# Adaptive-modulation weight streaming in finer pieces: eight pieces a chunk over four buffers, with the load schedule, chunk 11's place and the vector engine's steps retimed

A Trainium2 kernel in raw Bass, reviewed for correctness before it was run.

## The reference

~~~python
import math
import jax, jax.numpy as jnp
from jax import lax
import numpy as np
D_MODEL = 2048
BATCH = 1
SEQ = 128
DEPTH = 1
DEC_BATCH = 1
DEC_SEQ = 256
PAST_LEN = 128
GRID_W = 64
D_MIX = D_MODEL
GLA_WIDTH = D_MIX // 2
GLA_HEADS = 4
GLA_DV = GLA_WIDTH // GLA_HEADS
GLA_DK = GLA_DV // 2
GLA_KDIM = GLA_HEADS * GLA_DK
GLA_RANK = 16
GLA_TAU = 16.0
GLA_CHUNK = 64
HY_WIDTH = D_MIX - GLA_WIDTH
HY_ORDER = 2
HY_SHORT = 3
HY_BANDS = 16
HY_PE_DIM = 1 + 2 * HY_BANDS
HY_FILTER_HIDDEN = 64
HY_TARGET = 1e-2
HY_FAST_PCT = 0.3
HY_SLOW_PCT = 1.5
N_GROUPS = 4
EXP_PER_GROUP = 4
N_EXPERTS = N_GROUPS * EXP_PER_GROUP
TOP_K_IN_GROUP = 2
D_EXPERT = D_MODEL // 4
N_IN_COLS = 2 * GLA_KDIM + 2 * GLA_WIDTH + 2 * GLA_RANK + (HY_ORDER + 1) * HY_WIDTH
EPS = 1e-6
kernel_name = 'hybrid_gla_hyena_hmoe_diffusion_step'
def _rmsnorm(x, g):
    xf = x.astype(jnp.float32)
    y = xf * lax.rsqrt(jnp.mean(xf * xf, axis=-1, keepdims=True) + EPS)
    return (y * g.astype(jnp.float32)).astype(x.dtype)
def _gla_chunked(q, k, v, log_a, s0):
    B, L, H, DK = q.shape
    DV = v.shape[-1]
    C = GLA_CHUNK
    NC = L // C
    q = q.reshape(B, NC, C, H, DK)
    k = k.reshape(B, NC, C, H, DK)
    v = v.reshape(B, NC, C, H, DV)
    b = jnp.cumsum(log_a.reshape(B, NC, C, H, DK), axis=2)
    b_last = b[:, :, -1]
    q_t = q * jnp.exp(b)
    k_t = k * jnp.exp(-b)
    mask = jnp.tril(jnp.ones((C, C), dtype=bool))
    att = jnp.einsum('bnihk,bnjhk->bnhij', q_t, k_t)
    att = jnp.where(mask, att, 0.0)
    o_intra = jnp.einsum('bnhij,bnjhv->bnihv', att, v)
    k_s = k * jnp.exp(b_last[:, :, None] - b)
    upd = jnp.einsum('bnjhk,bnjhv->bnhkv', k_s, v)
    decay = jnp.exp(b_last)
    def step(S, inp):
        d, u = inp
        return d[..., None] * S + u, S
    s_final, s_in = lax.scan(step, s0, (jnp.moveaxis(decay, 1, 0), jnp.moveaxis(upd, 1, 0)))
    s_in = jnp.moveaxis(s_in, 0, 1)
    o_inter = jnp.einsum('bnihk,bnhkv->bnihv', q_t, s_in)
    return (o_intra + o_inter).reshape(B, L, H, DV), s_final
def _short_conv(u, w, b, n_seg):
    B, L, C = u.shape
    seg = L // n_seg
    pad = HY_SHORT // 2
    us = jnp.pad(u.reshape(B, n_seg, seg, C), ((0, 0), (0, 0), (pad, pad), (0, 0)))
    y = sum(us[:, :, j:j + seg] * w[j] for j in range(HY_SHORT)) + b
    return y.reshape(B, L, C)
def _hyena_filters(L, w1, b1, w2, b2, w3, freq):
    f32 = jnp.float32
    t = jnp.arange(L, dtype=f32)
    t01 = t / max(L - 1, 1)
    ang = 2.0 * math.pi * t / L
    bands = jnp.linspace(1e-4, HY_BANDS - 1, HY_BANDS, dtype=f32)
    pe = jnp.concatenate([t01[:, None], jnp.cos(ang[:, None] * bands), -jnp.sin(ang[:, None] * bands)], axis=-1)
    fr = freq.astype(f32)
    hdn = jnp.sin(fr * (pe @ w1.astype(f32) + b1.astype(f32)))
    hdn = jnp.sin(fr * (hdn @ w2.astype(f32) + b2.astype(f32)))
    filt = (hdn @ w3.astype(f32)).reshape(L, 2, HY_ORDER, HY_WIDTH)
    deltas = jnp.abs(jnp.linspace(math.log(HY_TARGET) / HY_SLOW_PCT, math.log(HY_TARGET) / HY_FAST_PCT, HY_WIDTH, dtype=f32))
    filt = filt * jnp.exp(-t01[:, None] * deltas)[:, None, None, :]
    filt = filt / jnp.sum(jnp.abs(filt), axis=(0, 1), keepdims=True)
    full = jnp.concatenate([filt[:, 0], jnp.zeros((1, HY_ORDER, HY_WIDTH), f32), jnp.flip(filt[1:, 1], axis=0)], axis=0)
    return jnp.fft.rfft(full, axis=0)
def _mixer(h, s0_f, s0_b, n_seg, l, p):
    B, L, _ = h.shape
    f32 = jnp.float32
    proj = h @ p['w_in'][l]
    sizes = (GLA_KDIM, GLA_KDIM, GLA_WIDTH, GLA_WIDTH, GLA_RANK, GLA_RANK, (HY_ORDER + 1) * HY_WIDTH)
    q, k, v, g, lr_f, lr_b, u_hy = jnp.split(proj, np.cumsum(sizes)[:-1].tolist(), axis=-1)
    q = q.astype(f32).reshape(B, L, GLA_HEADS, GLA_DK) * (GLA_DK ** -0.5)
    k = k.astype(f32).reshape(B, L, GLA_HEADS, GLA_DK)
    v = v.astype(f32).reshape(B, L, GLA_HEADS, GLA_DV)
    la_f = jax.nn.log_sigmoid((lr_f @ p['w_dec_f'][l] + p['b_dec_f'][l]).astype(f32)).reshape(B, L, GLA_HEADS, GLA_DK) / GLA_TAU
    la_b = jax.nn.log_sigmoid((lr_b @ p['w_dec_b'][l] + p['b_dec_b'][l]).astype(f32)).reshape(B, L, GLA_HEADS, GLA_DK) / GLA_TAU
    o_f, s_f = _gla_chunked(q, k, v, la_f, s0_f.astype(f32))
    o_b, s_b = _gla_chunked(jnp.flip(q, 1), jnp.flip(k, 1), jnp.flip(v, 1), jnp.flip(la_b, 1), s0_b.astype(f32))
    o = _rmsnorm(o_f + jnp.flip(o_b, 1), p['g_gla'][l]).reshape(B, L, GLA_WIDTH)
    y_gla = (o * jax.nn.silu(g.astype(f32))).astype(h.dtype)
    u_hy = _short_conv(u_hy, p['hy_conv_w'][l], p['hy_conv_b'][l], n_seg)
    parts = jnp.split(u_hy.astype(f32), HY_ORDER + 1, axis=-1)
    filt_f = _hyena_filters(L, p['hy_w1'][l], p['hy_b1'][l], p['hy_w2'][l], p['hy_b2'][l], p['hy_w3'][l], p['hy_freq'][l])
    z = parts[0]
    for n in range(HY_ORDER):
        conv = jnp.fft.irfft(jnp.fft.rfft(z, n=2 * L, axis=1) * filt_f[None, :, n], n=2 * L, axis=1)[:, :L]
        z = parts[n + 1] * (conv + p['hy_bias'][l, n].astype(f32) * z)
    y_hy = _rmsnorm(z, p['g_hy'][l]).astype(h.dtype)
    y = jnp.concatenate([y_gla, y_hy], axis=-1) @ p['w_out'][l]
    return y, s_f, s_b
def _moe(h, l, p):
    B, L, D = h.shape
    f32 = jnp.float32
    t = h.reshape(B * L, D)
    lg = (t @ p['w_router_grp'][l] + p['b_router_grp'][l]).astype(f32)
    pg = jax.nn.softmax(lg, axis=-1)
    grp = jnp.argmax(lg, axis=-1)
    p_grp = jnp.take_along_axis(pg, grp[:, None], axis=1)[:, 0]
    le = (t @ p['w_router_exp'][l] + p['b_router_exp'][l]).astype(f32).reshape(-1, N_GROUPS, EXP_PER_GROUP)
    le_sel = jnp.take_along_axis(le, grp[:, None, None], axis=1)[:, 0]
    top_v, top_i = lax.top_k(jax.nn.softmax(le_sel, axis=-1), TOP_K_IN_GROUP)
    top_v = top_v / jnp.sum(top_v, axis=-1, keepdims=True)
    ids = grp[:, None] * EXP_PER_GROUP + top_i
    gates = jnp.sum(jax.nn.one_hot(ids, N_EXPERTS, dtype=f32) * (p_grp[:, None] * top_v)[..., None], axis=1)
    out = jnp.zeros((B * L, D), f32)
    for e in range(N_EXPERTS):
        he = jax.nn.silu(t @ p['w_exp_gate'][l, e]) * (t @ p['w_exp_up'][l, e])
        out = out + gates[:, e:e + 1] * (he @ p['w_exp_down'][l, e]).astype(f32)
    return out.reshape(B, L, D).astype(h.dtype)
def _layer(x, cond, s0_f, s0_b, n_seg, l, p):
    mod = jax.nn.silu(cond) @ p['w_ada'][l] + p['b_ada'][l]
    sh1, sc1, gt1, sh2, sc2, gt2 = jnp.split(mod[:, None, :], 6, axis=-1)
    h = _rmsnorm(x, p['g_pre_mix'][l]) * (1.0 + sc1) + sh1
    y, s_f, s_b = _mixer(h, s0_f, s0_b, n_seg, l, p)
    x = x + gt1 * _rmsnorm(y, p['g_post_mix'][l])
    h = _rmsnorm(x, p['g_pre_ffn'][l]) * (1.0 + sc2) + sh2
    y = _moe(h, l, p)
    x = x + gt2 * _rmsnorm(y, p['g_post_ffn'][l])
    return x, s_f, s_b
def setup_inputs(seed: int = 0) -> dict:
    key = jax.random.key(seed)
    ks = iter(jax.random.split(key, 48))
    def nrm(shape, scale):
        return jax.random.normal(next(ks), shape, jnp.float32) * scale
    def gain(shape):
        return 1.0 + nrm(shape, 0.05)
    D = D_MODEL
    return {
        'x_prompt': nrm((BATCH, SEQ, D), 1.0),
        'x_sample': nrm((DEC_BATCH, DEC_SEQ, D), 1.0),
        'c': nrm((DEC_BATCH, D), 1.0),
        'state_gla_fwd': nrm((DEC_BATCH, DEPTH, GLA_HEADS, GLA_DK, GLA_DV), 1.0),
        'state_gla_bwd': nrm((DEC_BATCH, DEPTH, GLA_HEADS, GLA_DK, GLA_DV), 1.0),
        'c_ctx': nrm((D,), 1.0),
        'w_ada': nrm((DEPTH, D, 6 * D), 0.5 * D ** -0.5),
        'b_ada': nrm((DEPTH, 6 * D), 0.02),
        'g_pre_mix': gain((DEPTH, D)),
        'g_post_mix': gain((DEPTH, D)),
        'g_pre_ffn': gain((DEPTH, D)),
        'g_post_ffn': gain((DEPTH, D)),
        'w_in': nrm((DEPTH, D, N_IN_COLS), D ** -0.5),
        'w_dec_f': nrm((DEPTH, GLA_RANK, GLA_KDIM), GLA_RANK ** -0.5),
        'b_dec_f': nrm((DEPTH, GLA_KDIM), 0.1),
        'w_dec_b': nrm((DEPTH, GLA_RANK, GLA_KDIM), GLA_RANK ** -0.5),
        'b_dec_b': nrm((DEPTH, GLA_KDIM), 0.1),
        'g_gla': gain((DEPTH, GLA_DV)),
        'hy_conv_w': nrm((DEPTH, HY_SHORT, (HY_ORDER + 1) * HY_WIDTH), HY_SHORT ** -0.5),
        'hy_conv_b': nrm((DEPTH, (HY_ORDER + 1) * HY_WIDTH), 0.02),
        'hy_w1': nrm((DEPTH, HY_PE_DIM, HY_FILTER_HIDDEN), HY_PE_DIM ** -0.5),
        'hy_b1': nrm((DEPTH, HY_FILTER_HIDDEN), 0.1),
        'hy_w2': nrm((DEPTH, HY_FILTER_HIDDEN, HY_FILTER_HIDDEN), HY_FILTER_HIDDEN ** -0.5),
        'hy_b2': nrm((DEPTH, HY_FILTER_HIDDEN), 0.1),
        'hy_w3': nrm((DEPTH, HY_FILTER_HIDDEN, 2 * HY_ORDER * HY_WIDTH), HY_FILTER_HIDDEN ** -0.5),
        'hy_freq': gain((DEPTH, HY_FILTER_HIDDEN)),
        'hy_bias': nrm((DEPTH, HY_ORDER, HY_WIDTH), 0.1),
        'g_hy': gain((DEPTH, HY_WIDTH)),
        'w_out': nrm((DEPTH, D_MIX, D), D_MIX ** -0.5),
        'w_router_grp': nrm((DEPTH, D, N_GROUPS), D ** -0.5),
        'b_router_grp': nrm((DEPTH, N_GROUPS), 0.01),
        'w_router_exp': nrm((DEPTH, D, N_EXPERTS), D ** -0.5),
        'b_router_exp': nrm((DEPTH, N_EXPERTS), 0.01),
        'w_exp_gate': nrm((DEPTH, N_EXPERTS, D, D_EXPERT), D ** -0.5),
        'w_exp_up': nrm((DEPTH, N_EXPERTS, D, D_EXPERT), D ** -0.5),
        'w_exp_down': nrm((DEPTH, N_EXPERTS, D_EXPERT, D), D_EXPERT ** -0.5),
    }
def reference(x_prompt, x_sample, c, state_gla_fwd, state_gla_bwd, c_ctx, w_ada, b_ada,
              g_pre_mix, g_post_mix, g_pre_ffn, g_post_ffn, w_in, w_dec_f, b_dec_f, w_dec_b, b_dec_b,
              g_gla, hy_conv_w, hy_conv_b, hy_w1, hy_b1, hy_w2, hy_b2, hy_w3, hy_freq, hy_bias, g_hy,
              w_out, w_router_grp, b_router_grp, w_router_exp, b_router_exp, w_exp_gate, w_exp_up, w_exp_down):
    p = dict(w_ada=w_ada, b_ada=b_ada, g_pre_mix=g_pre_mix, g_post_mix=g_post_mix, g_pre_ffn=g_pre_ffn,
             g_post_ffn=g_post_ffn, w_in=w_in, w_dec_f=w_dec_f, b_dec_f=b_dec_f, w_dec_b=w_dec_b, b_dec_b=b_dec_b,
             g_gla=g_gla, hy_conv_w=hy_conv_w, hy_conv_b=hy_conv_b, hy_w1=hy_w1, hy_b1=hy_b1, hy_w2=hy_w2,
             hy_b2=hy_b2, hy_w3=hy_w3, hy_freq=hy_freq, hy_bias=hy_bias, g_hy=g_hy, w_out=w_out,
             w_router_grp=w_router_grp, b_router_grp=b_router_grp, w_router_exp=w_router_exp,
             b_router_exp=b_router_exp, w_exp_gate=w_exp_gate, w_exp_up=w_exp_up, w_exp_down=w_exp_down)
    rows = x_sample.shape[1] // GRID_W
    zero_state = jnp.zeros((x_prompt.shape[0], GLA_HEADS, GLA_DK, GLA_DV), jnp.float32)
    y_p = x_prompt
    y_s = x_sample
    new_f = []
    new_b = []
    for l in range(DEPTH):
        y_p, s_f, s_b = _layer(y_p, c_ctx[None, :], zero_state, zero_state, 1, l, p)
        new_f.append(s_f.astype(x_prompt.dtype))
        new_b.append(s_b.astype(x_prompt.dtype))
        y_s, _, _ = _layer(y_s, c, state_gla_fwd[:, l], state_gla_bwd[:, l], rows, l, p)
    new_state_gla_fwd = jnp.stack(new_f, axis=1)
    new_state_gla_bwd = jnp.stack(new_b, axis=1)
    return (y_p, y_s, new_state_gla_fwd, new_state_gla_bwd)
_drawn_inputs = setup_inputs
def setup_inputs(seed=0):
    import zlib
    import numpy as np
    out = dict(_drawn_inputs(seed))
    spreads = {}
    factors = {'state_gla_fwd': 8.0, 'g_post_ffn': 4.256}
    for name, (base, spread) in spreads.items():
        noise = np.random.default_rng([zlib.crc32(name.encode()), seed]).standard_normal(out[name].shape)
        drawn = base * np.exp(spread * noise) if base else spread * noise
        out[name] = __import__('jax').numpy.asarray(drawn.astype(out[name].dtype))
    for name, factor in factors.items():
        out[name] = (out[name] * factor).astype(out[name].dtype)
    return out
~~~

## The kernel before

This version passed the check below.

Parts that the change does not touch are left out, as marked.

~~~python
import math
from contextlib import ExitStack
import numpy as np
import concourse.bass as bass
from concourse import mybir
F32 = mybir.dt.float32
I32 = mybir.dt.int32
ALU = mybir.AluOpType
ACT = mybir.ActivationFunctionType
AX = mybir.AxisListType
P = 128
D = 2048
KT = D // P
SEQ, DEC = 128, 256
NT = (SEQ + DEC) // P
TOK = NT * P
COND = [0, 1, 1]
HEADS, DK, DV, CHUNK = 4, 128, 256, 64
NCH = TOK // CHUNK
RANK = 16
TAU = 16.0
HYW = 1024
HALF = HYW // 2
BANDS, HID = 16, 64
PE_DIM = 1 + 2 * BANDS
NG, EPG = 4, 4
NE = NG * EPG
DE = 512
EPS = 1e-6
NCOL = 512
COL_Q, COL_K, COL_V, COL_G = 0, 512, 1024, 2048
COL_LR, COL_HY = 3072, 3104
SLOT = 4096
RING = 3
BLK = 64
MAXB = NE + (2 * TOK - 2) // BLK
Y_ROWS = (NE - 1) * BLK + 3 * DEC
ORDER = (1, 2, 0)
MAGIC = 1.5 * 2.0 ** 23
TWO_PI_HI = 6.28125
TWO_PI_LO = 2 * math.pi - TWO_PI_HI
PI_SAFE = 3.1415925
TILES = [[0], [1, 2]]
NROW = 6
COS, SIN, COS_ODD, SIN_ODD, BACK = 0, 1, 2, 3, 4
NTAB = 10
def shape_constants():
# ... lines 48 to 60 left out
    base = np.concatenate([ident, tri, sel.reshape(P, 2 * P), total, np.tile(rows, (P, 1)), tokens], 1).astype(np.float32)
# ... lines 62 to 83 left out
N_ROWS = BLK + MAXB + 2 + TOK // BLK + MAXB + 1
class Engine:
# ... lines 86 to 92 left out
    def sync(self):
        self.e.wait_ge(*self.last)
ARENA = 26112
MIX = 6144
AT_ARENA = RING * SLOT
AT_HT = AT_ARENA + ARENA
AT_MOD = AT_HT + KT * TOK
AT_GAIN = AT_MOD + 6 * NCOL
MEM = AT_GAIN + 4 * NCOL
MOE_SLOTS = [0, SLOT, 2 * SLOT, 20480, 30720, 12288, 16384, 34816, 38912]
LOADS_A_EXPERT = 6
def build(nc, T):
    ctx = ExitStack()
    with ctx:
        def sb(name, shape, dt=F32):
            return ctx.enter_context(nc.sbuf_tensor("s_" + name, shape, dt))
        sems = {}
        def S(name):
            if name not in sems:
                sems[name] = ctx.enter_context(nc.semaphore(name))
# ... lines 113 to 146 left out
        ps = ctx.enter_context(nc.psum_tensor("ps", [P, 8, NCOL], F32))
        def region(start, *shape, rows=P):
            n = int(np.prod(shape))
            assert start + n <= ARENA, (start, n)
# ... lines 151 to 190 left out
        biasr = region(25600, HALF)
        def at(start, *shape, rows=P):
            v = mem[0:rows, start:start + int(np.prod(shape))]
            names = "abc"[:len(shape)]
# ... lines 195 to 218 left out
        def weights(e, j):
            i = (LOADS_A_EXPERT * e + j) % len(MOE_SLOTS)
            return mem[:, MOE_SLOTS[i]:MOE_SLOTS[i] + SLOT].rearrange("p (k n) -> p k n", k=8 if j < 4 else 2)
        hgT = at(43008, KT, BLK)
        heT = at(43008 + KT * BLK, 4, BLK)
        hg = at(AT_MOD, D, rows=BLK)
        first_x = at(AT_MOD, D // 2)
        he = at(AT_MOD + D, DE, rows=BLK)
        sg = at(AT_GAIN + 512, DE, rows=BLK)
        ysl = at(AT_GAIN + 1024, 2, NCOL)
        yga_at = [MOE_SLOTS[i] + o for i in (6, 7, 8) for o in (0, D)]
        yga = [[at(yga_at[2 * t + r], D) for r in range(2)] for t in range(NT)]
        gate_sb = [at(MOE_SLOTS[0] + c * D, 4, NCOL) for c in range(2)]
        ysq = at(MOE_SLOTS[1], 4, NCOL)
        h_dram = nc.dram_tensor("h_rows", [TOK, D], F32).ap()
        y_dram = nc.dram_tensor("y_slots", [Y_ROWS + 1, D], F32).ap()
        gate_dram = nc.dram_tensor("gate_rows", [2, D], F32).ap()
# ... lines 236 to 238 left out
        def nth_read(reader, key):
            names = used[uses[key][0]]
            return sum(reader in uses[k][1] for k in names[:uses[key][2]])
        def wait_read(eng, reader, key):
            eng.wait_ge(S(f"free_{reader}{uses[key][0]}"), nth_read(reader, key))
        def take(pe, bank, key, readers=("dve",)):
            assert key not in uses, key
            if used[bank]:
                for r in uses[used[bank][-1]][1]:
# ... lines 248 to 250 left out
        def filled(key):
            return S(f"full{uses[key][0]}")
        def read(eng, key):
            bank, _, nth = uses[key]
            eng.wait_ge(S(f"full{bank}"), nth)
            return bank
        def freed(reader, key):
            return S(f"free_{reader}{uses[key][0]}")
        loads, released = [], []
        def slot_view(slot):
            return ring_mem[:, SLOT * slot:SLOT * (slot + 1)]
        def next_slot(pe, src):
            i = len(loads)
# ... lines 264 to 266 left out
            pe.wait_ge(S(f"ring{slot}"), 16 * nth)
            return slot_view(slot).rearrange("p (k n) -> p k n", k=8)
        def slot_done(ins, key=None):
            if key is None:
                n = 1 + sum(s is S("ring_used") for s, _ in released)
                ins.then_inc(S("ring_used"), 1)
                released.append((S("ring_used"), n))
            else:
                ins.then_inc(filled(key), 1)
                released.append((filled(key), uses[key][2]))
        def w_block(w, row0, col0):
            return w[row0:row0 + 8 * P, col0:col0 + NCOL].rearrange("(k p) n -> p k n", p=P)
        w_ada, w_in, w_out = T["w_ada"][0], T["w_in"][0], T["w_out"][0]
        SCAN = [[(0, None, 0), (1, 0, 1), (2, 2, 3), (3, 3, 4), (4, 4, 5)],
                [(1, None, 0), (0, 0, 1), (5, 2, 3), (4, 3, 4), (3, 4, 5)]]
        STATE_IN = [{1: 0, 2: 2, 3: 3, 4: 4, 5: 5}, {0: 0, 5: 2, 4: 3, 3: 4, 2: 5}]
        ADA_BANK = 6
        ADA_KEYS = ["ada0", "ada1", "ada2", "ada3", "ada4", "ada5"]
        CHUNKS, PIECES = 16, 4
        ADA_SUMS = {("q", 1): 0, ("k", 1): 1, ("v0", 1): 2, ("v1", 0): 3, ("v1", 1): 4, ("g0", 0): 5, ("g0", 1): 6,
                    ("g1", 0): 7, ("g1", 1): 8, ("hy00", 1): 9, ("hy01", 1): 10, ("hy02", 0): 11, ("hy10", 0): 12,
                    ("wo1", 0): 13, ("wo2", 0): 14, ("wo3", 0): 15}
        PIECES_AFTER = {1: 2, 2: 4, 3: 3, 4: 3, 5: 2, 6: 3, 7: 4, 8: 3, 9: 5, 10: 4, 11: 3, 12: 2, 13: 3, 14: 2, 15: 3,
                        16: 2, 17: 4, 18: 1, 20: 1, 22: 1, 24: 1, 25: 2, 27: 2, 28: 3, 29: 1}
        assert sum(PIECES_AFTER.values()) == CHUNKS * PIECES
        def chunk_place(m):
            return 2 + m // 4, m // 2 % 2, m % 2
        def piece_src(n):
            q, a, b = chunk_place(n // PIECES)
            rows = n % PIECES * 4 * P
            cols = q * D + 2 * a * NCOL
            return w_ada[rows:rows + 4 * P, cols:cols + 2 * NCOL].rearrange("(k p) (j c) -> p k j c", p=P, c=NCOL)[
                :, :, :, b * 256:(b + 1) * 256]
        def piece_view(n):
            at_ = 2 * SLOT + n % 2 * (SLOT // 2)
            return mem[:, at_:at_ + SLOT // 2].rearrange("p (k n) -> p k n", k=4)
        SUMS_AT = [{1: AT_ARENA + 2 * MIX, 3: AT_ARENA, 5: AT_ARENA + 1536, 7: AT_ARENA, 8: AT_ARENA + 1536,
                    10: AT_ARENA + 1536, 14: AT_ARENA + MIX}.get(m, AT_MOD) for m in range(CHUNKS)]
        def chunk_sums(m):
            at_ = SUMS_AT[m]
            return mem[:, at_:at_ + 2 * NCOL].rearrange("p (c n) -> p c n", c=2)
        def chunk_key(m):
            return f"chunk{m}"
        HYENA_BLOCKS = [(0, 0, None), (0, 1, None), (0, 2, 0), (1, 1, 1), (1, 0, 2), (1, 2, 3)]
        TURNED = {c: f"zx{hb}{part}{NT - 1}" for hb, part, c in HYENA_BLOCKS if c is not None}
        block = ctx.enter_context(nc.Block())
        @block.tensor
        def _(pe):
            mm, tr = nc.tensor.matmul, nc.tensor.transpose
            pe.wait_ge(S("in_base"), 16)
            pe.wait_ge(S("in_rowsA"), 16 * 6)
            take(pe, 5, "colA")
            tr(ps[:, 5, 0:50], rowsA, ident[0:50, 0:50]).then_inc(filled("colA"), 1)
            pe.wait_ge(S("in_rowsB"), 32)
# ... lines 321 to 324 left out
            mm(ps[0:HID, 3, 0:TOK], w1s, pe_sb, start=True, stop=True).then_inc(filled("hid1"), 1)
            def ada_sum(m):
                q, a, b = chunk_place(m)
                key, bank = chunk_key(m), 7
                take(pe, bank, key)
                pe.wait_ge(S("chunk_ready"), m + 1)
                for c in range(2):
                    for j in range(2):
                        r = 32 * (2 * a + j)
                        mi = mm(ps[r:r + 32, bank, b * 256:(b + 1) * 256], one_col[:, c, :],
                                chunk_sums(m)[:, c, j * 256:(j + 1) * 256], start=(c == 0), stop=(c == 1),
                                skip_group_check=True)
                mi.then_inc(filled(key), 1)
            ada_at = [0]
            def ada_step():
                third, k = divmod(ada_at[0], KT)
                ada_at[0] += 1
                w = next_slot(pe, w_ada[k * P:(k + 1) * P, third * SLOT:(third + 1) * SLOT])
                for n in range(8):
                    bank, j = ADA_BANK + n // 4, n % 4
                    key = ADA_KEYS[third * 2 + n // 4]
                    if k == 0 and j == 0:
                        take(pe, bank, key)
                    m = mm(ps[32 * j:32 * j + 32, bank, :], sT[:, k, :], w[:, n, :], start=(k == 0),
                           stop=(k == KT - 1), skip_group_check=True)
                    if k == KT - 1 and n == 3:
                        m.then_inc(filled(key), 1)
                slot_done(m, key if k == KT - 1 else None)
# ... lines 353 to 376 left out
            mod_columns(1, 3)
            def project_half(key, kind, w, col0, kh, readers=("act",), between=None, banks=(0, 1, 2, 3),
                             head=iter(()), turn=iter(())):
                n = 4 if kind == "fm" else NT
                v = next_slot(pe, w_block(w, kh * 8 * P, col0))
                for m_ in range(n):
# ... lines 383 to 387 left out
                    for k in range(8):
# ... lines 389 to 404 left out
                        if (m_ * 8 + k + 1) % n == 0:
                            next(head, None)
                    next(turn, None)
                if (key, kh) in ADA_SUMS:
                    ada_sum(ADA_SUMS[key, kh])
            def project(key, kind, w, col0, readers=("act",), banks=(0, 1, 2, 3)):
                for kh in range(2):
                    project_half(key, kind, w, col0, kh, readers, None, banks)
            project("q", "fm", w_in, COL_Q)
            pe.wait_ge(S("in_lr"), 16)
# ... lines 415 to 428 left out
            project("v0", "tm", w_in, COL_V)
            project("v1", "tm", w_in, COL_V + NCOL)
            for d in range(2):
                pe.wait_ge(S("ks_ready"), d + 1)
# ... lines 433 to 465 left out
                    mm(ps[:, o, 0:DV], attm[:, t % 2, d, :], vtm[:, t, h * DV:(h + 1) * DV], start=(d == 0),
                       stop=False, skip_group_check=True)
                inter = [(d, c) for d in range(2) for c in (2 * t, 2 * t + 1) if c in STATE_IN[d]]
                for d, c in inter:
                    r = CHUNK * (c % 2)
                    m = mm(ps[r:r + CHUNK, o, 0:DV], Pb[d][:, h, c * CHUNK:(c + 1) * CHUNK],
                           Sst[:, d, STATE_IN[d][c], :], start=False, stop=(d, c) == inter[-1],
                           skip_group_check=True)
                m.then_inc(filled(f"o{h}{t}"), 1)
            def gla_head(h):
                yield from gla_updates(h)
                gla_scores(h, 0)
                yield
                for t in range(NT):
                    if t + 1 < NT:
                        gla_scores(h, t + 1)
                    gla_output(h, t)
                    yield
            def hy_turn(hb, part, banks=(2, 3, 2)):
                for t in range(NT):
                    if t == 0:
                        wait_read(pe, "dve", f"hy{hb}{part}_3")
                    key, bank = f"zx{hb}{part}{t}", banks[t]
                    toks = slice(0, SEQ) if t == 0 else slice(SEQ + t - 1, TOK, 2)
                    take(pe, bank, key, ("act",))
                    for m_ in range(4):
                        m = tr(ps[:, bank, m_ * P:(m_ + 1) * P], hyT[:, m_, toks], ident)
                    m.then_inc(filled(key), 1)
                    yield
            def transform(src, table, key, bank, readers):
                take(pe, bank, key, readers)
                mm(ps[:, bank, :], dft[:, table, :], src, start=True, stop=True).then_inc(filled(key), 1)
            def filter_taps(ho):
                pe.wait_ge(S("in_w3"), 32 * (ho + 1))
                if ho == 0:
                    pe.wait_ge(S("hdn_ready"), 1)
                for t in range(NT):
                    for d in range(2):
                        half, key = slice(HID * d, HID * (d + 1)), f"f{ho}{t}{d}"
                        take(pe, (7, 4, 5, 6, 7, 4)[2 * t + d], key)
                        mm(ps[:, uses[key][0], :], hdn[half, t * P:(t + 1) * P], w3[half, :], start=True,
                           stop=True).then_inc(filled(key), 1)
            def filter_norms(ho):
                pe.wait_ge(S("absf_ready"), NT * (ho + 1))
                for s, tiles in enumerate(TILES):
                    take(pe, 5 + s, f"norm{ho}{s}")
                    for t in tiles:
# ... lines 513 to 530 left out
            def conv_back(ho):
                for t in range(NT):
# ... lines 533 to 536 left out
                               stop=(i == 1))
                    m.then_inc(filled(f"c{ho}{t}"), 1)
            project_half("g1", "tm", w_in, COL_G + NCOL, 0)
            project_half("g1", "tm", w_in, COL_G + NCOL, 1, head=gla_head(0))
            for hb, part, ho in HYENA_BLOCKS:
                where = (f"hy{hb}{part}", "fm", w_in, COL_HY + part * HYW + hb * HALF)
                both = ("act", "dve")
                if (hb, part) == (0, 0):
                    project_half(*where, 0, both, head=gla_head(1))
                    project_half(*where, 1, both, head=gla_head(2))
                    continue
                if (hb, part) == (0, 1):
                    head = gla_head(3)
                    next(head)
                    project_half(*where, 0, both, head=head, turn=hy_turn(0, 0, (7, 7, 7)))
                    project_half(*where, 1, both)
                    continue
                if ho == 0:
                    project_half(*where, 0, both, turn=hy_turn(0, 1, (7, 7, 7)))
                else:
                    project_half(*where, 0, both)
                if ho > 0:
                    conv_back(ho - 1)
                filter_taps(ho)
                project_half(*where, 1, readers=("act", "dve"), between=lambda: filter_norms(ho))
                filter_spectrum(ho)
                for _ in hy_turn(hb, part):
                    pass
                conv_ahead(ho)
            def turn_y(g, banks):
                pe.wait_ge(*((S("ygla_ready"), NT * HEADS), (S("yhy_ready"), NT))[g])
                for kt in range(8):
                    bank = banks[kt % 2]
                    take(pe, bank, f"yT{g}{kt}", ("act",))
                    for t in range(NT):
                        src = gtm[:, t, kt * P:(kt + 1) * P] if g == 0 else \
                            z2[:, t, kt // 4, (kt % 4) * P:(kt % 4 + 1) * P]
# ... lines 574 to 577 left out
            def out_half(nb, kh):
                project_half(f"wo{nb}", "tm", w_out, nb * NCOL, kh, ("act", "dve"), None,
                             (0, 1, 2) if nb % 2 == 0 else (3, 4, 5))
            turn_y(0, (0, 1))
# ... lines 582 to 657 left out
            for bank in (2, 3):
                last = used[bank][-1]
                for r in uses[last][1]:
                    wait_read(pe, r, last)
            pe.wait_ge(S("first_rows"), 1)
            for part in range(2):
# ... lines 664 to 694 left out
            def expert_block(e, b):
# ... lines 696 to 718 left out
                for kh in range(2):
                    weights_in(e, 4 + kh)
                    for k in range(2):
                        for n in range(4):
                            half = slice(BLK * (n % 2), BLK * (n % 2 + 1))
                            m = mm(ps[half, 4 + n // 2, :], heT[:, 2 * kh + k, :],
                                   weights(e, 4 + kh)[:, k, n * NCOL:(n + 1) * NCOL],
                                   start=(kh + k == 0), stop=(kh + k == 2), skip_group_check=True)
                    m.then_inc(S(f"used{4 + kh}"), 1)
# ... lines 728 to 737 left out
            def stored_rows(t, bank, js):
                for j in js:
                    mm(ps[:, bank + j, :], ident[:, :], yga[t][0][:, j * NCOL:(j + 1) * NCOL], start=True, stop=False)
            def kept_rows(t, bank):
                for j in range(4):
# ... lines 743 to 762 left out
            pe.wait_ge(S("pairs_joined"), 3)
            pe.wait_ge(S("rows_gated"), 1)
            pe.wait_ge(S("rows_squared"), 1)
            stored_rows(ORDER[2], 4, range(4))
            kept_rows(ORDER[2], 4)
        @block.sync
        def _(sp):
            sp.dma_start(rowsA[0:16, :], T["c_ctx"].rearrange("(k p) -> k p", p=P)).then_inc(S("in_rowsA"), 16)
            sp.dma_start(rowsA[16:32, :], T["c"][0].rearrange("(k p) -> k p", p=P)).then_inc(S("in_rowsA"), 16)
            sp.dma_start(rowsA[32:40, :], T["g_hy"][0].rearrange("(k p) -> k p", p=P)).then_inc(S("in_rowsA"), 16)
            sp.dma_start(rowsA[40:42, :], T["g_gla"][0].rearrange("(k p) -> k p", p=P)).then_inc(S("in_rowsA"), 16)
            sp.dma_start(rowsA[42:46, :], T["b_dec_f"][0].rearrange("(k p) -> k p", p=P)).then_inc(S("in_rowsA"), 16)
            sp.dma_start(rowsA[46:50, :], T["b_dec_b"][0].rearrange("(k p) -> k p", p=P)).then_inc(S("in_rowsA"), 16)
            sp.dma_start(base[:, :], T["k_base"]).then_inc(S("in_base"), 16)
            pieces = [0]
            def load_piece():
                n = pieces[0]
                pieces[0] += 1
                if n < 2:
                    sp.wait_ge(*released[max(i for i in range(KT) if loads[i][0] == 2)])
                else:
                    sp.wait_ge(S("piece_used"), n - 1)
                v = piece_view(n).rearrange("p k (j c) -> p k j c", j=2)
                for j in range(2):
                    sp.dma_start(v[:, :, j, :], piece_src(n)[:, :, j, :]).then_inc(S(f"piece{n % 2}"), 16)
            for i, (slot, src) in enumerate(loads):
                before = [n for n in range(i) if loads[n][0] == slot]
                if before:
                    sp.wait_ge(*released[before[-1]])
                v = slot_view(slot)
                if len(src.shape) == 3:
                    v = v.rearrange("p (k n) -> p k n", k=8)
                sp.dma_start(v, src).then_inc(S(f"ring{slot}"), 16)
                for _ in range(PIECES_AFTER.get(i - KT, 0)):
                    load_piece()
            wu, wg, wd = T["w_exp_up"][0], T["w_exp_gate"][0], T["w_exp_down"][0]
            def load_weights(e, j):
                if j < 4:
                    w = (wu, wg)[j % 2][e].rearrange("(p k) n -> p k n", k=KT)[:, 8 * (j // 2):8 * (j // 2) + 8, :]
                else:
                    w = wd[e].rearrange("(p k) n -> p k n", k=4)[:, 2 * (j - 4):2 * (j - 4) + 2, :]
                i = (LOADS_A_EXPERT * e + j) % len(MOE_SLOTS)
                sp.dma_start(weights(e, j), w).then_inc(S(f"w{i}"), 16)
            wait_read(sp, "dve", "c32")
            load_weights(0, 3)
            sp.wait_ge(S("piece_used"), CHUNKS * PIECES)
            load_weights(0, 2)
            for s in (1, 0):
# ... lines 811 to 842 left out
        def _(pool):
            g = Engine(pool, S("pool_step"))
            g.op(nc.gpsimd.memset(sT[:, :, :], 0.0), S("sT_zero"))
            g.op(nc.gpsimd.memset(mod[:, :, :], 0.0), S("rows_zero"))
            g.op(nc.gpsimd.memset(gain[:, :, :], 0.0), S("rows_zero"))
# ... lines 848 to 857 left out
            pool.wait_ge(S("rows_zero"), 2)
            bias = T["b_ada"][0].rearrange("(q j n) -> j q n", j=4, n=NCOL)
            for c in range(2):
                pool.dma_start(mod[c:P:32, :, :], bias).then_inc(S("in_rows"), 16)
# ... lines 862 to 873 left out
            w3v = T["hy_w3"][0].rearrange("h (d o c) -> h d o c", d=2, o=2)
            def load_w3(hb, o):
                for d in range(2):
                    pool.dma_start(w3[HID * d:HID * (d + 1), :], w3v[:, d, o, hb * HALF:(hb + 1) * HALF]
# ... lines 878 to 890 left out
            for i in range(3):
                rows = slice((NE - 1) * BLK + i * DEC, (NE - 1) * BLK + (i + 1) * DEC)
                pool.dma_start(y_dram[rows, :], T["x_sample"][0]).then_inc(S("y_filled"), 16)
            pool.wait_ge(S("in_base"), 16)
            pool.dma_start(y_dram[Y_ROWS:Y_ROWS + 1, :].rearrange("o (r n) -> (o r) n", r=8), base[2:10, 2 * P:4 * P]
# ... lines 896 to 900 left out
            for hb in range(2):
                for o in range(2):
                    ho = 2 * hb + o
                    cols = slice(hb * HALF, (hb + 1) * HALF)
                    if ho > 0:
                        pool.wait_ge(S("taps_read"), ho)
                        load_w3(hb, o)
                        if ho == 2:
                            pool.dma_start(decay, T["k_decay"][:, :, cols]).then_inc(S("in_decay"), 16)
                        pool.wait_ge(S("G_done"), ho)
                    pool.dma_start(biasr, T["hy_bias"][0, o:o + 1, cols].broadcast_to([P, HALF])).then_inc(S("in_bias"), 16)
            pool.wait_ge(S("mod_ready"), 2)
            for c in range(2):
# ... lines 914 to 966 left out
        def _(act):
            a = Engine(act, S("act_step"))
            A = nc.scalar.activation
# ... lines 970 to 1039 left out
            def head_squares(h, t):
# ... lines 1041 to 1044 left out
                a.op(A(junk, ps[:, b, 0:DV], ACT.Square, accum_out=stat[:, c:c + 1]), freed("act", f"o{h}{t}"))
            def conv_middle(hb, part, m_):
                key, c = f"hy{hb}{part}_{m_}", part * 8 + hb * 4 + m_
                b = read(act, key)
                a.op(A(hyT[:, m_, :], ps[:, b, 0:TOK], ACT.Identity, bias=colB[:, 72 + c:73 + c],
                       scale=colB[:, 24 + c:25 + c]), freed("act", key))
            def rows_out(hb, part, t):
                copy_out(f"zx{hb}{part}{t}", zx[:, part, t, :])
            for t in range(NT):
# ... lines 1054 to 1156 left out
            for part in range(2):
                act.wait_ge(S("rows_chosen"), part + 1)
                a.op(A(first_x[:, part * NCOL:(part + 1) * NCOL], ps[:, 2 + part, :], ACT.Copy), S("rows_kept"))
            act.wait_ge(S("tables_ready"), 1)
# ... lines 1161 to 1179 left out
            with act.Fori(0, stored) as b:
# ... lines 1181 to 1186 left out
                for c in range(2):
                    act.dma_start(rows[:, :, c, :], ysl[c * BLK:(c + 1) * BLK, :, :]).then_inc(S("y_stored"), 16)
            def weigh(t):
                act.wait_ge(S(f"y_gathered{t}0"), 16)
# ... lines 1191 to 1210 left out
        def _(dve):
# ... lines 1212 to 1241 left out
            sine_argument("hid1", 0, HID)
            def mod_chunk(m):
                if m == 0:
                    dve.wait_ge(S("in_rows"), 16 * 10)
                b = read(dve, chunk_key(m))
                q, a, h = chunk_place(m)
                r, cols = slice(64 * a, 64 * a + 64), slice(256 * h, 256 * h + 256)
                v.op(ve.tensor_tensor(mod[r, q, cols], mod[r, q, cols], ps[r, b, cols], ALU.add),
                     freed("dve", chunk_key(m)))
            def mod_row(q):
# ... lines 1252 to 1254 left out
                    v.op(ve.tensor_tensor(mod[:, q, :], mod[:, q, :], ps[:, b, :], ALU.add), freed("dve", ADA_KEYS[q]))
                if q % 3 == 0:
                    return
                v.sync()
                g = gain[:, {1: 0, 2: 1, 4: 2, 5: 3}[q], :]
                if q % 3 == 1:
                    v.op(ve.scalar_tensor_tensor(out=mod[:, q, :], in0=mod[:, q, :], scalar=1.0, in1=g, op0=ALU.add,
                                                 op1=ALU.mult), S("mod_ready"))
                else:
                    v.op(ve.tensor_tensor(mod[:, q, :], mod[:, q, :], g, ALU.mult), S("mod_ready"))
            def ada_steps():
                for m in range(CHUNKS):
                    before = [i for i in range(m) if SUMS_AT[i] == SUMS_AT[m]]
                    if before:
                        bank, _, nth = uses[chunk_key(before[-1])]
                        dve.wait_ge(S(f"full{bank}"), nth)
                    for i in range(PIECES):
                        n = PIECES * m + i
                        dve.wait_ge(S(f"piece{n % 2}"), 32 * (n // 2 + 1))
                        for k in range(4):
                            for c in range(2):
                                w, scale, o = piece_view(n)[:, k, :], sT[:, 4 * i + k, c:c + 1], chunk_sums(m)[:, c, :]
                                if i + k == 0:
                                    v.op(ve.tensor_scalar(o, w, scale, None, ALU.mult))
                                else:
                                    if c == 0:
                                        v.sync()
                                    last = (k == 3 and c == 1)
                                    v.op(ve.scalar_tensor_tensor(out=o, in0=w, scalar=scale, in1=o, op0=ALU.mult,
                                                                 op1=ALU.add), S("piece_used") if last else None)
                            if i == PIECES - 1 and k == 3:
                                v.sync()
                                dve.sem_inc(S("chunk_ready"), 1)
                            yield
            ada = ada_steps()
            def run(n):
                for _ in range(n):
                    next(ada)
            inverse_roots(0, NT)
            for t in range(NT):
                v.op(ve.tensor_scalar(h_tm[:, t, :], x_sb[:, t, :], stat[:, t:t + 1], None, ALU.mult), S("x_scaled"))
            sine_argument("hid2", 1, P)
            mod_row(0)
            mod_row(1)
            def mod_columns(q, i):
                b = read(dve, f"modT{q}")
                v.op(ve.tensor_copy(modT[:, i, :, :].rearrange("p c (j m) -> p c j m", j=4),
                                    ps[:, b, :].rearrange("p (m j r) -> p r j m", m=4, j=4)[:, 0:2, :, :]),
                     freed("dve", f"modT{q}"))
# ... lines 1304 to 1307 left out
            for kt in range(KT):
                for c, toks in ((0, slice(0, SEQ)), (1, slice(SEQ, TOK))):
                    v.op(ve.tensor_scalar(hT[:, kt, toks], hT[:, kt, toks], modT[:, 1, c, kt:kt + 1],
                                          modT[:, 0, c, kt:kt + 1], ALU.mult, ALU.add),
                         S("h_modulated") if c == 1 else None)
            run(26)
            for d in range(2):
                for h in range(HEADS):
                    b = read(dve, f"la{d}{h}")
                    wait_read(dve, "act", f"la{d}{h}")
                    v.op(ve.tensor_scalar(Pb[d][:, h, :], ps[:, b, 0:TOK], colA[:, 42 + 4 * d + h:43 + 4 * d + h], 0.0,
                                          ALU.add, ALU.min), freed("dve", f"la{d}{h}"))
            run(4)
            dve.wait_ge(S("pool_const"), 1)
            LAST = (CHUNK - 1, 0)
            chunks = lambda x: x.rearrange("p h (c s) -> p (h c) s", s=CHUNK)
            for d in range(2):
# ... lines 1325 to 1330 left out
                v.sync()
                last = chunks(Bb[d])[:, :, LAST[d]:LAST[d] + 1].to_broadcast([P, HEADS * NCH, CHUNK])
                v.op(ve.tensor_tensor(chunks(Tb[d]), last, chunks(Bb[d]), ALU.subtract), S("decay_sums"))
            mod_chunk(0)
            run(14)
            wait_read(dve, "act", "q_3")
            wait_read(dve, "act", "k_3")
            for d in range(2):
# ... lines 1339 to 1344 left out
                v.op(ve.tensor_tensor(Tb[d], kf, Tb[d], ALU.mult), S("ks_ready"))
            mod_chunk(1)
            run(20)
            mod_chunk(2)
            run(16)
            mod_chunk(3)
            mod_row(2)
            run(16)
            mod_chunk(4)
            run(20)
            mod_chunk(5)
            run(16)
            mod_chunk(6)
            run(4)
            def state_updates(h):
                for i in range(5):
                    if i == 1 and h > 0:
                        dve.wait_ge(S("state_out"), 32 * h)
                    if i == 2:
# ... lines 1364 to 1393 left out
            def gla_head(h):
# ... lines 1395 to 1397 left out
                for t in range(NT):
# ... lines 1399 to 1401 left out
                    meanwhile(h, 5 + t)
            def short_conv(hb, part, m_):
                key, c = f"hy{hb}{part}_{m_}", part * 8 + hb * 4 + m_
                b = read(dve, key)
# ... lines 1406 to 1498 left out
            wait_read(dve, "act", "g0_2")
            mod_chunk(7)
            gla_head(0)
            mod_chunk(8)
            gla_head(1)
            wait_read(dve, "act", "g1_2")
            gla_head(2)
            mod_chunk(9)
            gla_head(3)
            run(3)
            short_conv(0, 1, 0)
            run(2)
            short_conv(0, 1, 1)
            inverse_roots(8, NT * HEADS)
            for t in range(NT):
                for h in range(HEADS):
                    o, c = gtm[:, t, h * DV:(h + 1) * DV], 8 + t * HEADS + h
                    v.op(ve.tensor_scalar(o, o, stat[:, c:c + 1], None, ALU.mult), S("ygla_ready"))
            short_conv(0, 1, 2)
            run(3)
            short_conv(0, 1, 3)
            mod_chunk(10)
            run(12)
            mod_chunk(11)
            for hb, part, ho in HYENA_BLOCKS[2:]:
                if ho > 0:
                    long_conv(ho - 1)
                    if ho == 2:
                        mod_chunk(12)
                    gate_conv(ho - 1)
                filter_sums(ho, lambda: run(4))
                for m_ in range(4):
                    short_conv(hb, part, m_)
                filter_spectrum(ho)
            long_conv(3)
            run(8)
            gate_conv(3)
            inverse_roots(20, NT)
            for t in range(NT):
                z = z2[:, t, :, :].rearrange("p a b -> p (a b)")
                v.op(ve.tensor_scalar(z, z, stat[:, 20 + t:21 + t], None, ALU.mult), S("yhy_ready"))
            mod_chunk(13)
            mod_columns(3, 0)
            def h_columns2(t):
                for g in (1, 3):
                    b = read(dve, f"h2T{t}{g}")
                    for i in range(4):
                        kt = 4 * g + i
                        v.op(ve.tensor_scalar(hT[:, kt, t * P:(t + 1) * P], ps[:, b, i * P:(i + 1) * P],
                                              modT[:, 1, COND[t], kt:kt + 1], modT[:, 0, COND[t], kt:kt + 1],
                                              ALU.mult, ALU.add), freed("dve", f"h2T{t}{g}") if i == 3 else None)
            def weigh_rows(nb, t):
                js = slice(nb * NCOL, (nb + 1) * NCOL)
                b = read(dve, f"wo{nb}_{t}")
                v.op(ve.tensor_tensor(y_sb[:, t, js], y_sb[:, t, js], ps[:, b, :], ALU.mult), freed("dve", f"wo{nb}_{t}"))
# ... lines 1554 to 1569 left out
            mod_row(4)
            run(16)
            dve.wait_ge(S("in_gate"), 16 * NT)
            for nb in range(4):
# ... lines 1574 to 1576 left out
                if nb == 3:
                    mod_chunk(14)
                    mod_chunk(15)
                    mod_columns(4, 1)
                    mod_row(5)
# ... lines 1582 to 1597 left out
            def over(x, n):
                return x.unsqueeze(2).to_broadcast([P, NT, n])
            step(ve.tensor_tensor(r_log, lg, br.unsqueeze(1).to_broadcast([P, NT, NG + NE]), ALU.add), freed("dve", "router"))
            def first_largest(x, out, top):
# ... lines 1602 to 1728 left out
_INS = ["x_prompt", "x_sample", "c", "state_gla_fwd", "state_gla_bwd", "c_ctx", "w_ada", "b_ada", "g_pre_mix",
# ... lines 1730 to 1732 left out
_OUTS = [("y_prompt", (1, SEQ, D)), ("y_sample", (1, DEC, D)), ("new_fwd", (1, 1, HEADS, DK, DV)),
         ("new_bwd", (1, 1, HEADS, DK, DV))]
def kernel(**inputs):
# ... lines 1736 to 1740 left out
    T = {name: nc.dram_tensor("in_" + name, a.shape, mybir.dt.from_np(a.dtype), kind="ExternalInput").ap()
         for name, a in arrays.items()}
    for name, shape in _OUTS:
        T[name] = nc.dram_tensor("out_" + name, shape, F32, kind="ExternalOutput").ap()
# ... lines 1745 to 1748 left out
~~~

## The change

The w_ada columns that the vector engine reduces into chunk sums now arrive in pieces of two row blocks instead of four, in four quarter-slot buffers instead of two halves, so that loads run further ahead and buffers free sooner. `PIECES_AFTER` is retuned to issue more pieces early. Chunk 11 is summed on the tensor engine right after the last hy01 turn rather than at the end of the hy02 half. On the vector engine `mod_chunk(10)` and `mod_chunk(11)` move earlier, and four steps move from before the Hyena loop to after `long_conv(3)`.

~~~diff
--- before.py
+++ after.py
@@ -281,26 +281,26 @@
                 [(1, None, 0), (0, 0, 1), (5, 2, 3), (4, 3, 4), (3, 4, 5)]]
         STATE_IN = [{1: 0, 2: 2, 3: 3, 4: 4, 5: 5}, {0: 0, 5: 2, 4: 3, 3: 4, 2: 5}]
         ADA_BANK = 6
         ADA_KEYS = ["ada0", "ada1", "ada2", "ada3", "ada4", "ada5"]
-        CHUNKS, PIECES = 16, 4
+        CHUNKS, PIECES = 16, 8
         ADA_SUMS = {("q", 1): 0, ("k", 1): 1, ("v0", 1): 2, ("v1", 0): 3, ("v1", 1): 4, ("g0", 0): 5, ("g0", 1): 6,
-                    ("g1", 0): 7, ("g1", 1): 8, ("hy00", 1): 9, ("hy01", 1): 10, ("hy02", 0): 11, ("hy10", 0): 12,
+                    ("g1", 0): 7, ("g1", 1): 8, ("hy00", 1): 9, ("hy01", 1): 10, ("hy10", 0): 12,
                     ("wo1", 0): 13, ("wo2", 0): 14, ("wo3", 0): 15}
-        PIECES_AFTER = {1: 2, 2: 4, 3: 3, 4: 3, 5: 2, 6: 3, 7: 4, 8: 3, 9: 5, 10: 4, 11: 3, 12: 2, 13: 3, 14: 2, 15: 3,
-                        16: 2, 17: 4, 18: 1, 20: 1, 22: 1, 24: 1, 25: 2, 27: 2, 28: 3, 29: 1}
+        PIECES_AFTER = {1: 8, 2: 8, 3: 3, 4: 6, 5: 4, 6: 7, 7: 7, 8: 8, 9: 9, 10: 7, 11: 5, 12: 4, 13: 6, 14: 4,
+                        15: 6, 16: 4, 17: 8, 18: 2, 20: 2, 22: 2, 24: 2, 25: 4, 27: 4, 28: 6, 29: 2}
         assert sum(PIECES_AFTER.values()) == CHUNKS * PIECES
         def chunk_place(m):
             return 2 + m // 4, m // 2 % 2, m % 2
         def piece_src(n):
             q, a, b = chunk_place(n // PIECES)
-            rows = n % PIECES * 4 * P
+            rows = n % PIECES * 2 * P
             cols = q * D + 2 * a * NCOL
-            return w_ada[rows:rows + 4 * P, cols:cols + 2 * NCOL].rearrange("(k p) (j c) -> p k j c", p=P, c=NCOL)[
+            return w_ada[rows:rows + 2 * P, cols:cols + 2 * NCOL].rearrange("(k p) (j c) -> p k j c", p=P, c=NCOL)[
                 :, :, :, b * 256:(b + 1) * 256]
         def piece_view(n):
-            at_ = 2 * SLOT + n % 2 * (SLOT // 2)
-            return mem[:, at_:at_ + SLOT // 2].rearrange("p (k n) -> p k n", k=4)
+            at_ = 2 * SLOT + n % 4 * (SLOT // 4)
+            return mem[:, at_:at_ + SLOT // 4].rearrange("p (k n) -> p k n", k=2)
         SUMS_AT = [{1: AT_ARENA + 2 * MIX, 3: AT_ARENA, 5: AT_ARENA + 1536, 7: AT_ARENA, 8: AT_ARENA + 1536,
                     10: AT_ARENA + 1536, 14: AT_ARENA + MIX}.get(m, AT_MOD) for m in range(CHUNKS)]
         def chunk_sums(m):
             at_ = SUMS_AT[m]
@@ -480,9 +480,9 @@
                     if t + 1 < NT:
                         gla_scores(h, t + 1)
                     gla_output(h, t)
                     yield
-            def hy_turn(hb, part, banks=(2, 3, 2)):
+            def hy_turn(hb, part, banks=(2, 3, 2), chunk=None):
                 for t in range(NT):
                     if t == 0:
                         wait_read(pe, "dve", f"hy{hb}{part}_3")
                     key, bank = f"zx{hb}{part}{t}", banks[t]
@@ -490,8 +490,10 @@
                     take(pe, bank, key, ("act",))
                     for m_ in range(4):
                         m = tr(ps[:, bank, m_ * P:(m_ + 1) * P], hyT[:, m_, toks], ident)
                     m.then_inc(filled(key), 1)
+                    if t == NT - 1 and chunk is not None:
+                        ada_sum(chunk)
                     yield
             def transform(src, table, key, bank, readers):
                 take(pe, bank, key, readers)
                 mm(ps[:, bank, :], dft[:, table, :], src, start=True, stop=True).then_inc(filled(key), 1)
@@ -551,9 +553,9 @@
                     project_half(*where, 0, both, head=head, turn=hy_turn(0, 0, (7, 7, 7)))
                     project_half(*where, 1, both)
                     continue
                 if ho == 0:
-                    project_half(*where, 0, both, turn=hy_turn(0, 1, (7, 7, 7)))
+                    project_half(*where, 0, both, turn=hy_turn(0, 1, (7, 7, 7), 11))
                 else:
                     project_half(*where, 0, both)
                 if ho > 0:
                     conv_back(ho - 1)
@@ -777,15 +779,15 @@
             pieces = [0]
             def load_piece():
                 n = pieces[0]
                 pieces[0] += 1
-                if n < 2:
+                if n < 4:
                     sp.wait_ge(*released[max(i for i in range(KT) if loads[i][0] == 2)])
                 else:
-                    sp.wait_ge(S("piece_used"), n - 1)
+                    sp.wait_ge(S("piece_used"), n - 3)
                 v = piece_view(n).rearrange("p k (j c) -> p k j c", j=2)
                 for j in range(2):
-                    sp.dma_start(v[:, :, j, :], piece_src(n)[:, :, j, :]).then_inc(S(f"piece{n % 2}"), 16)
+                    sp.dma_start(v[:, :, j, :], piece_src(n)[:, :, j, :]).then_inc(S(f"piece{n % 4}"), 16)
             for i, (slot, src) in enumerate(loads):
                 before = [n for n in range(i) if loads[n][0] == slot]
                 if before:
                     sp.wait_ge(*released[before[-1]])
@@ -1269,21 +1271,21 @@
                         bank, _, nth = uses[chunk_key(before[-1])]
                         dve.wait_ge(S(f"full{bank}"), nth)
                     for i in range(PIECES):
                         n = PIECES * m + i
-                        dve.wait_ge(S(f"piece{n % 2}"), 32 * (n // 2 + 1))
-                        for k in range(4):
+                        dve.wait_ge(S(f"piece{n % 4}"), 32 * (n // 4 + 1))
+                        for k in range(2):
                             for c in range(2):
-                                w, scale, o = piece_view(n)[:, k, :], sT[:, 4 * i + k, c:c + 1], chunk_sums(m)[:, c, :]
+                                w, scale, o = piece_view(n)[:, k, :], sT[:, 2 * i + k, c:c + 1], chunk_sums(m)[:, c, :]
                                 if i + k == 0:
                                     v.op(ve.tensor_scalar(o, w, scale, None, ALU.mult))
                                 else:
                                     if c == 0:
                                         v.sync()
-                                    last = (k == 3 and c == 1)
+                                    last = (k == 1 and c == 1)
                                     v.op(ve.scalar_tensor_tensor(out=o, in0=w, scalar=scale, in1=o, op0=ALU.mult,
                                                                  op1=ALU.add), S("piece_used") if last else None)
-                            if i == PIECES - 1 and k == 3:
+                            if i == PIECES - 1 and k == 1:
                                 v.sync()
                                 dve.sem_inc(S("chunk_ready"), 1)
                             yield
             ada = ada_steps()
@@ -1513,14 +1515,14 @@
             for t in range(NT):
                 for h in range(HEADS):
                     o, c = gtm[:, t, h * DV:(h + 1) * DV], 8 + t * HEADS + h
                     v.op(ve.tensor_scalar(o, o, stat[:, c:c + 1], None, ALU.mult), S("ygla_ready"))
+            mod_chunk(10)
             short_conv(0, 1, 2)
-            run(3)
             short_conv(0, 1, 3)
-            mod_chunk(10)
-            run(12)
+            run(7)
             mod_chunk(11)
+            run(4)
             for hb, part, ho in HYENA_BLOCKS[2:]:
                 if ho > 0:
                     long_conv(ho - 1)
                     if ho == 2:
@@ -1530,9 +1532,9 @@
                 for m_ in range(4):
                     short_conv(hb, part, m_)
                 filter_spectrum(ho)
             long_conv(3)
-            run(8)
+            run(12)
             gate_conv(3)
             inverse_roots(20, NT)
             for t in range(NT):
                 z = z2[:, t, :, :].rearrange("p a b -> p (a b)")
~~~

## The check

The check is the build for the chip, then a run in the instruction-level simulator with its race detector on. The run must end, and the outputs must be finite and agree with the reference within bounds. The ways it can end:

A. it passes
B. a data race: two accesses to the same memory (SBUF, PSUM or DRAM) that nothing orders, a PSUM bank conflict among them
C. a semaphore race: a wait that different increments can meet, or an increment or clear that is not ordered with a wait and can change what the wait sees
D. deadlock or hang: instructions wait on each other for ever, whether the build finds the cycle, the simulator stops, or the run times out
E. NaN or inf turns up in an output or on the way
F. wrong values: finite, but they differ from the reference by more than the check allows
G. a read of memory that was never written or still holds another tile's data, or an access out of bounds
H. the build refuses the kernel: no space, an operand or instruction that the hardware rules do not allow, or a check of the builder such as low-precision accumulation
I. the chip stops the program with an error

## The review, before the run

**Piece buffers (safe).** Piece n fills quarter `n % 4` of slot 2. The first four pieces wait for slot 2's last release. Later ones wait `piece_used >= n - 3`, which means piece n-4 is fully read. `piece_used` still rises once a piece, at `k == 1 and c == 1`, and k = 1 never takes the `tensor_scalar` branch. Two DMAs give 32 per piece, and the wait is `32 * (n // 4 + 1)`. Piece n+4 is not issued until piece n is used, so no foreign increment can meet that wait.

**Indices (safe).** `sT[:, 2 * i + k]` covers 0..15, and the source rows are `n % 8 * 2 * P`. The `PIECES_AFTER` values sum to 128.

**Bank 7 (safe).** The order chunk10, zx010..zx012, chunk11 is unchanged. `take` waits for ACT's read of zx012. `mod_chunk(10)` needs only hy01's second half, so placing it before two short convolutions closes no cycle.

**Early load schedule (safe).** A chunk is still 16 yields, and a piece is now 2. With C pieces issued after load L, load L+1 needs 2C-8 steps.
- L = 2 to 5 need 24, 30, 42, 50; the vector engine reaches 26, 30, 44, 64.
- L = 6 to 11 need 64, 78, 94, 112, 126, 136; it reaches 64, 80, 96, 116, 132, 136.
- From L = 11 on, the cumulative counts equal the old ones.

**Step count against chunk 12 (least trust).** The steps inside `gla_head` are not shown, but the old version passed, and that bounds them. Call X the steps done just before `short_conv(0, 1, 2)`.
- Chunk 13 shares `AT_MOD` with chunk 12. The 209th step therefore waits on `full7` for chunk 12, which the tensor engine sums only after the first half of hy10.
- Before hy10, the tensor engine must pass `hy_turn(1, 1)`. That waits for `short_conv(1, 1, 3)`, which follows `filter_sums(1)` on the vector engine.
- So the old count at the end of `filter_sums(1)` cannot exceed 208, or the old version would have hung.
- `ada_sum(12)` waits `chunk_ready >= 13`, which is 208 steps. `mod_chunk(12)` comes after `long_conv(1)` and waits for that sum. So the old count there was at least 208.
- With no step hidden between those points, the old count was exactly 208: X + 15 + 4 + 4, so X = 185.

Other lines agree. The new `run(7)` then ends at 192, exactly the end of chunk 11. Loads 18, 20, 22 and 24 each carry one old piece, four steps, per filter.

The new count is 185 + 7 + 4 = 196 at the loop, 200 after `filter_sums(0)` and 204 after `filter_sums(1)`. `mod_chunk(12)` has not moved. The four missing steps now come in `run(12)` after `long_conv(3)`, two blocks too late.

The tensor engine then stands in `ada_sum(12)` at `chunk_ready >= 13`. The vector engine stands in `mod_chunk(12)` waiting for that sum, four steps short of finishing chunk 12. Neither can move.

The sync engine is tight there too. Load 19 needs 204 steps, now met only inside `filter_sums(1)`, and load 21 needs 208. If `filter_sums(1)` reads its norm before its steps, the stop comes one load earlier. It would be the same kind of failure.

**Could hidden code rescue it?** The change would need four more steps in `short_conv`, `filter_spectrum` or `long_conv` between `filter_sums(1)` and `mod_chunk(12)`. If every block ran them, the copy in block 0 would already have pushed the old count past 208, or else X would fall below 185 and chunk 11 would not be ready after `run(7)`. Only steps peculiar to block 1 would serve, and nothing visible suggests them.

**Numerics.** The order of additions over k is unchanged, so the sums match bit for bit.

Chances: A 9%, B 2%, C 1%, D 84%, E 0%, F 2%, G 1%, H 1%, I 0%.
Forecast: D.

## The result

The version deadlocked.

~~~text
DeadlockException: Deadlock detected!
simulate(): machine quiescent with 34 timeline(s) still parked — deadlock:
  core 0 I-1542: parked on DeviceAcquire { device: Engine { engine: PE, component: WAIT_STAGE }, role: OTHER, parts: DeviceParts { mask: 65535, mode: 0 } }
  core 0 I-1542: parked on SemWait { wait: SyncWait { sync_type: semaphore, id: 127, ant_name: Some("chunk_ready"), wait_mode: sem_ge_imm, wait_value: Some(13), wait_reg: None }, receive_overhead_ns: 29 }
  core 0 I-1543: parked on DeviceAcquire { device: Engine { engine: PE, component: WAIT_STAGE }, role: OTHER, parts: DeviceParts { mask: 65535, mode: 0 } }
  core 0 I-1544: parked on DeviceAcquire { device: Engine { engine: PE, component: WAIT_STAGE }, role: OTHER, parts: DeviceParts { mask: 65535, mode: 0 } }
  core 0 I-1545: parked on DeviceAcquire { device: Engine { engine: PE, component: WAIT_STAGE }, role: OTHER, parts: DeviceParts { mask: 65535, mode: 0 } }
  core 0 I-1547: parked on DeviceAcquire { device: Engine { engine: PE, component: WAIT_STAGE }, role: OTHER, parts: DeviceParts { mask: 65535, mode: 0 } }
  core 0 I-4627: parked on SemWait { wait: SyncWait { sync_type: semaphore, id: 192, ant_name: Some("piece_used"), wait_mode: sem_ge_imm, wait_value: Some(103), wait_reg: None }, receive_overhead_ns: 0 }
  core 0 I-5268: parked on SemWait { wait: SyncWait { sync_type: semaphore, id: 209, ant_name: Some("taps_read"), wait_mode: sem_ge_imm, wait_value: Some(3), wait_reg: None }, receive_overhead_ns: 8 }
  core 0 I-5670: parked on SemWait { wait: SyncWait { sync_type: semaphore, id: 126, ant_name: Some("free_dve7"), wait_mode: sem_ge_imm, wait_value: Some(21), wait_reg: None }, receive_overhead_ns: 8 }
  core 0 I-5672: parked on DeviceAcquire { device: Engine { engine: Activation, component: WAIT_STAGE }, role: OTHER, parts: DeviceParts { mask: 65535, mode: 0 } }
  core 0 I-5674: parked on DeviceAcquire { device: Engine { engine: Activation, component: WAIT_STAGE }, role: OTHER, parts: DeviceParts { mask: 65535, mode: 0 } }
  core 0 I-5676: parked on DeviceAcquire { device: Engine { engine: Activation, component: WAIT_STAGE }, role: OTHER, parts: DeviceParts { mask: 65535, mode: 0 } }
  core 0 I-5678: parked on DeviceAcquire { device: Engine { engine: Activation, component: WAIT_STAGE }, role: OTHER, parts: DeviceParts { mask: 65535, mode: 0 } }
  core 0 I-5680: parked on DeviceAcquire { device: Engine { engine: Activation, component: WAIT_STAGE }, role: OTHER, parts: DeviceParts { mask: 65535, mode: 0 } }
[cut]
~~~

## The repair

A later version passed the same check. Against the failing version:

~~~diff
--- before.py
+++ after.py
@@ -1515,31 +1515,31 @@
             for t in range(NT):
                 for h in range(HEADS):
                     o, c = gtm[:, t, h * DV:(h + 1) * DV], 8 + t * HEADS + h
                     v.op(ve.tensor_scalar(o, o, stat[:, c:c + 1], None, ALU.mult), S("ygla_ready"))
             mod_chunk(10)
             short_conv(0, 1, 2)
             short_conv(0, 1, 3)
             run(7)
             mod_chunk(11)
-            run(4)
+            run(8)
             for hb, part, ho in HYENA_BLOCKS[2:]:
                 if ho > 0:
                     long_conv(ho - 1)
                     if ho == 2:
                         mod_chunk(12)
                     gate_conv(ho - 1)
                 filter_sums(ho, lambda: run(4))
                 for m_ in range(4):
                     short_conv(hb, part, m_)
                 filter_spectrum(ho)
             long_conv(3)
-            run(12)
+            run(8)
             gate_conv(3)
             inverse_roots(20, NT)
             for t in range(NT):
                 z = z2[:, t, :, :].rearrange("p a b -> p (a b)")
                 v.op(ve.tensor_scalar(z, z, stat[:, 20 + t:21 + t], None, ALU.mult), S("yhy_ready"))
             mod_chunk(13)
             mod_columns(3, 0)
             def h_columns2(t):
                 for g in (1, 3):
~~~

## Which parts matter

Each of these was run through the same check:

- only the part of the repair at lines 1524 to 1524 (from `run(4)`) of the failing version: passed the check
- only the part of the repair at lines 1536 to 1536 (from `run(12)`) of the failing version: deadlocked, as before

## Why

**The fault.** The vector engine now runs four steps too few before it asks for chunk 12's sum. The shortfall comes about in this way:
- Before the loop over `HYENA_BLOCKS[2:]`, `run(3)` and `run(12)` became `run(7)` and `run(4)`: 11 steps instead of 15.
- The missing four went to `run(12)` after `long_conv(3)`.
- `mod_chunk(12)` stayed where it was, in the trip with `ho == 2`.

A chunk is 8 pieces of 2 steps. `chunk_ready` rises only at the sixteenth, so `chunk_ready` >= 13 needs 13 × 16 = 208 steps.

**Code order.**
- On the tensor engine, `("hy10", 0): 12` puts `ada_sum(12)` at the end of the first half of hy10. That is before `conv_back(1)` and `filter_taps(2)`. After its `take` it waits at `pe.wait_ge(S("chunk_ready"), m + 1)`.
- On the vector engine, `filter_sums(1, ...)` runs its four steps. The four short convolutions, `filter_spectrum(1)`, `long_conv(1)` and then `mod_chunk(12)` follow. No `run` is visible between them.

The tensor engine waits for steps that stand after `mod_chunk(12)` in the vector engine's stream. `mod_chunk(12)` waits for the sum that the tensor engine has not made.

**The message fits these numbers.**
- The tensor engine is parked on `chunk_ready` at 13, which is `ada_sum(12)`.
- The `piece_used` wait at 103 comes from `n - 3` with n = 106. The previous piece, 105, passed its wait at 102, so `piece_used` stands at exactly 102: 204 or 205 steps.
- `PIECES_AFTER` reaches 106 pieces after entry 18, so piece 106 is the first after entry 20.
- The step counts give the same figure. With X = 185 steps before `short_conv(0, 1, 2)`, the count is 185 + 7 + 4 + 4 + 4 = 204. The old order gave 185 + 15 + 4 + 4 = 208.

The sync engine is a victim. Chunk 12 uses pieces 96 to 103, and these were already issued. The `taps_read` wait at 3 is another victim, since `filter_taps(2)` comes after `ada_sum(12)`.

**The repair.** `run(4)` became `run(8)` before the loop. The count is then 200 at the loop, 204 after `filter_sums(0)` and 208 after `filter_sums(1)`, so `chunk_ready` reaches 13 before the vector engine stops for the sum. It must not go beyond 208 there. Chunks 12 and 13 share `AT_MOD`, and the 209th step waits for chunk 12's sum.

The part runs decide. `run(8)` before the loop passed by itself, so it is the whole cure, and a real one, because the missing work now precedes the wait. Changing only `run(12)` to `run(8)` deadlocked as before, because that line stands after `mod_chunk(12)`. It only gives back the four steps to keep the total.

The finer pieces, the four buffers, the new `PIECES_AFTER` and chunk 11's new place are all kept in the version that passed.

**Not settled.** The printed list is cut and shows no wait that is clearly the vector engine's. That it stands at `mod_chunk(12)`, and not a little before, is inferred from the code. It cannot have passed it. The line on `free_dve7` at 21 names no engine, and its key cannot be counted from the lines shown. How the left-out code absorbs four extra steps when only `run(8)` is applied is not shown either; that run passed.

## On a chip

It would hang on a chip too, because both sides are plain semaphore waits that no increment can ever meet. The Trainium skill's page "Debugging Trainium Hangs" lists an unsatisfiable set of semaphore waits as a cause of kernel hangs; the hang itself was not run on a chip.

## The review in hindsight

The review named the fault and the letter. The deciding step was to bound the hidden steps by the fact that the old version passed. Chunk 12's sum allows no more than 208 steps after `filter_sums(1)`, and `mod_chunk(12)` needs no fewer, which gave "X = 185". From there "200 after `filter_sums(0)` and 204 after `filter_sums(1)`" followed.

The tool's `piece_used` wait at 103 puts the count at 204 or 205, which agrees. The step rested on a stated assumption, "With no step hidden between those points", and the result agrees with it.

The review left open a stop one load earlier, at load 19. It did not happen: the sync engine got past entry 18's pieces and stopped at the first piece after entry 20. No real flaw shows.

## What to carry to other kernels

When background work is cut into steps and spread through another engine's program, a retiming that keeps the total can still deadlock. Count the steps done before every point where that engine waits for a result built from them, and compare with the number the producer's semaphore needs. Where lines are hidden, a version known to pass gives bounds from both sides: enough steps before the wait, and no step that refills the buffer ahead of work that the buffer's last reader must wait for. A step moved to after the wait cannot help to meet it: the four moved into the later `run` did not, and changing only that line cured nothing.
